# A change to a kernel

A Trainium2 kernel in Tile for eight cores. Each change is traced through the code before it is run; then its result is given, and at the end why.

## The inputs

From the reference program:

~~~python
D_MODEL = 2048
BATCH = 1
SEQ = 256
DEPTH = 1
CHUNK = 64
EPS = 1e-6
GLA_HEADS = 4
GLA_DK = 128
GLA_DV = 256
GLA_GATE_RANK = 16
GLA_GATE_TAU = 16.0
GDN_HEADS = 8
GDN_DK = 128
GDN_DV = 128
GDN_CONV = 4
MIX_WIDTH = GLA_HEADS * GLA_DV + GDN_HEADS * GDN_DV
GLA_QK = GLA_HEADS * GLA_DK
GLA_V = GLA_HEADS * GLA_DV
GDN_QK = GDN_HEADS * GDN_DK
GDN_V = GDN_HEADS * GDN_DV
SPLIT_SIZES = (GLA_QK, GLA_QK, GLA_V, GLA_GATE_RANK, GLA_V,
               GDN_QK, GDN_QK, GDN_V, GDN_HEADS, GDN_HEADS, GDN_V)
IN_COLS = sum(SPLIT_SIZES)
D_FF = ((8 * D_MODEL // 3 + 255) // 256) * 256
kernel_name = "hybrid_gla_gated_deltanet_block"
_drawn_inputs = setup_float32
def setup_float32(seed: int = 0) -> dict:
    key = jax.random.key(0)
    ks = jax.random.split(key, 20)
    f32 = jnp.float32
    def nrm(k, shape, scale):
        return jax.random.normal(k, shape, f32) * scale
    def gain(k, n):
        return 1.0 + 0.02 * jax.random.normal(k, (n,), f32)
    dt = jnp.exp(jax.random.uniform(ks[9], (GDN_HEADS,), f32, np.log(1e-3), np.log(1e-1)))
    dt_bias = dt + jnp.log(-jnp.expm1(-dt))
    return {
        "x": jax.random.normal(ks[0], (BATCH, SEQ, D_MODEL), f32),
        "attn_norm_w": gain(ks[1], D_MODEL),
        "w_in": nrm(ks[2], (D_MODEL, IN_COLS), D_MODEL ** -0.5),
        "gla_gate_w2": nrm(ks[3], (GLA_GATE_RANK, GLA_QK), GLA_GATE_RANK ** -0.5),
        "gla_gate_b": nrm(ks[4], (GLA_QK,), 0.01),
        "gla_norm_w": gain(ks[5], GLA_DV),
        "gdn_conv_w": nrm(ks[6], (GDN_CONV, 2 * GDN_QK + GDN_V), GDN_CONV ** -0.5),
        "gdn_a_log": jnp.log(jax.random.uniform(ks[7], (GDN_HEADS,), f32, 1.0, 16.0)),
        "gdn_dt_bias": dt_bias,
        "gdn_norm_w": gain(ks[8], GDN_DV),
        "w_out": nrm(ks[10], (MIX_WIDTH, D_MODEL), MIX_WIDTH ** -0.5),
        "ffn_norm_w": gain(ks[11], D_MODEL),
        "w_gate": nrm(ks[12], (D_MODEL, D_FF), D_MODEL ** -0.5),
        "w_up": nrm(ks[13], (D_MODEL, D_FF), D_MODEL ** -0.5),
        "w_down": nrm(ks[14], (D_FF, D_MODEL), D_FF ** -0.5),
        "final_norm_w": gain(ks[15], D_MODEL),
    }
def setup_float32(seed=0):
    import zlib
    import numpy as np
    out = dict(_drawn_inputs(seed))
    spreads = {}
    factors = {'gla_gate_b': 8.0,
     'gla_norm_w': 6.693,
     'gdn_norm_w': 7.032,
     'ffn_norm_w': 4.437,
     'final_norm_w': 2.746}
    for name, (base, spread) in spreads.items():
        noise = np.random.default_rng([zlib.crc32(name.encode()), seed]).standard_normal(out[name].shape)
        drawn = base * np.exp(spread * noise) if base else spread * noise
        out[name] = __import__('jax').numpy.asarray(drawn.astype(out[name].dtype))
    for name, factor in factors.items():
        out[name] = (out[name] * factor).astype(out[name].dtype)
    return out
def setup_inputs():
    return {k: jnp.asarray(v).astype(jnp.bfloat16) for k, v in setup_float32(0).items()}
~~~

## The kernel

This version passes the check below. Parts that the changes do not touch are left out, as marked.

~~~python
import numpy as np
import ml_dtypes
import concourse.bass as bass
import concourse.tile as tile
from concourse import mybir
from concourse.replica_groups import get_hbm_peer
BF = mybir.dt.bfloat16
F32 = mybir.dt.float32
ACT = mybir.ActivationFunctionType
OP = mybir.AluOpType
AX = mybir.AxisListType
ALL = ("core_a", "core_b", "hbm")
HALF = ("hbm", "core_a", "core_b")
EPS = 1e-6
NEG = -1.0e9
def input_shard_spec():
    return {
        "gdn_a_log": (ALL,),
        "gdn_dt_bias": (ALL,),
        "x": (None, None, "hbm"),
        "attn_norm_w": ("hbm",),
        "w_in": ("hbm", None),
# ... lines 23 to 32 left out
    def same(n):
        return (r // n) == (c // n)
# ... lines 35 to 50 left out
NCONST = 12
def blk(r):
    return (r % 2) * 4 + r // 2
def kernel(tc, ins, outs):
# ... lines 55 to 59 left out
    with tc.sbuf_pool(name="sb", bufs=1) as sb, tc.psum_pool(name="ps", bufs=8) as psp, tc.sbuf_pool(name="wk", bufs=2) as wk:
        def P(shape, dt=F32, name="ps"):
            return psp.tile(shape, dt, name=name, tag="ps")
        nid = [0]
        def S(shape, dt=BF, name=None, tag=None):
            nid[0] += 1
            return sb.tile(shape, dt, name=name or f"s{nid[0]}", tag=tag or f"t{nid[0]}")
# ... lines 67 to 93 left out
        for j, nm in enumerate(("bk", "bq", "bv", "av")):
# ... lines 95 to 100 left out
        def big(out, in_, lim=3):
            d = nc.sync.dma_start(out=out, in_=in_)
            bigs.append(d)
            if len(bigs) > lim + 1 and lim:
                tc.add_manual_dep(d.ins, bigs[-lim - 1].ins.name, mybir.DependencyInfo(mybir.DependencyClass.Sync, mybir.DependencyReason.DATA), reason="in flight")
            return d
        def loadw(nm, off, n, parts=1):
            wt[nm] = slot[nm]
            q = 8 // parts
            for j in range(parts):
                big(wt[nm][:, j * q:(j + 1) * q, :], win[:, j * q:(j + 1) * q, bass.ds(off, n)])
# ... lines 112 to 141 left out
        tx = {nm: S([128, 256], BF, "tx_" + nm, "tx_" + {"bz": "bk", "ag": "bq"}.get(nm, nm)) for nm in pk_}
        rx = {nm: S([128, 256], BF, "rx_" + nm) for nm in pk_}
# ... lines 144 to 146 left out
        with tc.collective(replica_groups=groups, shared_outs=[t[:] for b in bufs for t in b], sems=24) as cc:
            used = [0]
            def fl(t):
                a = t if isinstance(t, bass.AP) else t[:]
                n = len(a.shape)
                return a if n == 2 or (n == 3 and a.shape[1] == 8) else a.rearrange("p a b -> p (a b)" if n == 3 else "p r a b -> p r (a b)")
            def send(dst, src):
                sem = cc.sems[used[0]]
                used[0] += 1
                n = cc.remote_dma_broadcast_einops(fl(dst), fl(src), remote_sem=sem, repeat="R p f -> S p R f")
                cc.wait_inc(sem, n, acquire=[fl(dst)])
            def p2p(nm):
                sem = cc.sems[used[0]]
                used[0] += 1
                for arm in tc.SwitchCoreId([mybir.EngineType.Pool], n=128):
                    p = get_hbm_peer(arm.pa)
                    cc.remote_dma(rx[nm][:], tx[nm][:], remote_sem=sem, pid=p.peer_pid, routing_id=p.peer_routing_id, dma_engine_mask=p.peer_dma_mask)
                cc.wait_inc(sem, 16, acquire=[rx[nm][:]])
            body(tc, nc, S, P, wk, locals())
def body(tc, nc, S, P, wk, L):
    stc, stn = L["stc"], L["stn"]
    cst, xt, stg, albt, wt, wab, w2, xo, fwb, ins, big = (L[k] for k in "cst xt stg albt wt wab w2 xo fwb ins big".split())
    mx_s, mx_r, h_s, h_r, q_s, q_r, ff_s, ff_r, y_s, y_r, send, out = (L[k] for k in "mx_s mx_r h_s h_r q_s q_r ff_s ff_r y_s y_r send out".split())
    V, A, G, T = nc.vector, nc.scalar, nc.gpsimd, nc.tensor
    tx, rx, p2p = L["tx"], L["rx"], L["p2p"]
    idn = cst[:, IDN, :]
    def mm(o, l, r, st=True, sp=True):
        T.matmul(o, l, r, start=st, stop=sp)
    def act(o, i, f, **k):
        A.activation(out=o, in_=i, func=f, **k)
    def stt(o, a, s, b, o0, o1, **k):
        V.scalar_tensor_tensor(out=o, in0=a, scalar=s, in1=b, op0=o0, op1=o1, **k)
    def vv(o, a, b, op):
        V.tensor_tensor(o, a, b, op)
    def cp(e, o, i):
        if e:
            V.tensor_copy(out=o, in_=i)
        else:
            A.copy(out=o, in_=i)
    def colconst(v, name):
        t = S([128, 1], F32, name)
        V.memset(t[:], v)
        return t
    one1 = S([128, 128], BF, "one1")
    V.memset(one1[:], 1.0)
    def warm(p, n):
        for _ in range(n):
            mm(p, one1[:], one1[:, 0:p.shape[-1]])
# ... lines 195 to 199 left out
    c_one = colconst(1.0, "c_one")
    c_40 = colconst(40.0, "c_40")
# ... lines 202 to 211 left out
    R2 = range(2)
# ... lines 213 to 242 left out
    abp = P([128, 2, 32])
    warm(abp[:, :, :].rearrange("p a b -> p (a b)")[:, 0:64], 10)
    for i in R2:
        for k in range(8):
            mm(abp[:, i], hT[:, k, i * 128:(i + 1) * 128], wab[:, k, :], k == 0, k == 7)
# ... lines 248 to 252 left out
    nea = S([128, 1], F32, "nea")
    def diags(s):
        for j in range(4 * s, 4 * s + 4):
            V.tensor_scalar(diag[:, j, :], idn, pc[:, 16 + j:17 + j], None, OP.mult)
    def params():
        pst = P([128, 5], BF, "pst")
        T.transpose(pst[:], stn[:], idn[0:5, 0:5])
        V.tensor_copy(out=pc[:, 28:33], in_=pst[:])
    def part_items(w, sl, sink, sp=True, w_=0):
        box = {}
        def nth(k):
            def f():
                if k == 0:
                    box["p"] = P([128, 256])
                    warm(box["p"][:, 0:128], w_)
                mm(box["p"][:], w[:, k, sl], hT[:, k, :], k == 0, sp and k == 7)
                if k == 7:
                    sink(box["p"])
            return f
        return [nth(k) for k in range(8)]
    def give(nm, w_=0):
        def f(p):
            A.copy(out=tx[nm][:], in_=p[:])
            p2p(nm)
        return part_items(wt[nm], oth, f, True, w_)
    def keep(nm, post):
        box = {}
        def got():
            mm(box["p"][:], idn, rx[nm][:], False, True)
            post(box["p"])
        return part_items(wt[nm], own, lambda p: box.update(p=p), False) + [got]
    def both(nm):
        def f(p):
            vv(tx[nm][:], p[:], rsb[:], OP.mult)
            p2p(nm)
        return part_items(wt[nm], slice(0, 128), f)
    def run(items):
        for f in items:
            f()
    def pre_post(nm, dst):
        def f(p):
            t = S([128, 260], BF, "pre_" + nm)
            V.memset(t[:, 0:3], 0.0)
            vv(t[:, 3:259], p[:], rsb[:], OP.mult)
            dst[nm] = t
        return f
    def sigm(e, z):
        act(e, z, ACT.Relu, bias=c_40[:])
        act(e, e, ACT.Exp, scale=-1.0, bias=c_40[:])
        act(e, e, ACT.Ln, bias=c_one[:])
        act(e, e, ACT.Exp, scale=-1.0)
    def conv_T(pre, s):
        p = P([128, 256])
        for j in range(4):
            mm(p[:], diag[:, 4 * s + j, :], pre[:, j:j + 256], j == 0, j == 3)
        return p
    pre = {}
    run(give("bk"))
    pstc = P([128, 12], BF, "pstc")
    T.transpose(pstc[:], stc[:], idn[0:12, 0:12])
    V.tensor_copy(out=pc[:, 16:28], in_=pstc[:])
    diags(1)
    K, Q, VV = keep("bk", pre_post("bk", pre)), keep("bq", pre_post("bq", pre)), keep("bv", pre_post("bv", pre))
    run(K[:8])
    rab = S([128, 2, 33], F32, "rab")
    vv(rab[:], tab, rx["ab"][:].rearrange("p (t c) -> p t c", t=2), OP.add)
    rs = S([128, 2], F32, "rs")
    act(rs[:], rab[:, :, 32], ACT.Ln, scale=1.0 / 2048, bias=c_eps[:])
    act(rs[:], rs[:], ACT.Exp, scale=-0.5)
    act(nea[:], albt[:, 0:1], ACT.Exp)
    V.tensor_copy(out=al[:], in_=albt[:])
    V.tensor_scalar(nea[:], nea[:], -1.0, None, OP.mult)
    diags(0)
    abp = rab[:, :, 0:32].rearrange("p t (a b) -> p t a b", b=8)
    ab = S([128, 2, 2], F32, "ab")
    for i in R2:
        V.tensor_scalar(ab[:, i, :], abp[:, i, 0:2, bass.ds(pv_, 1)].rearrange("p a b -> p (a b)"), rs[:, i:i + 1], None, OP.mult)
    V.tensor_scalar(ab[:, :, 0], ab[:, :, 0], al[:, 1:2], None, OP.add)
    V.tensor_scalar(ab[:, :, 1], ab[:, :, 1], -1.0, None, OP.mult)
    sp = S([128, 2, 2], F32, "sp")
    act(sp[:], ab[:], ACT.Abs)
    act(sp[:], sp[:], ACT.Exp, scale=-1.0)
    act(sp[:], sp[:], ACT.Ln, bias=c_one[:])
    QP = give("bq")
    run(QP[:4])
    rsp = P([128, 256])
    for i in range(2):
        mm(rsp[:, i * 128:(i + 1) * 128], rs[:, i:i + 1].to_broadcast([128, 128]), idf)
    rsb = S([128, 256], F32, "rsb")
    V.tensor_copy(out=rsb[:], in_=rsp[:])
    run(QP[4:7])
    run(QP[7:])
    stt(sp[:], ab[:], 0.0, sp[:], OP.max, OP.add)
    gl = S([128, 2], F32, "gl")
    V.tensor_scalar(gl[:], sp[:, :, 0], nea[:], None, OP.mult)
    lnb = S([128, 2, 2], F32, "lnb")
    V.tensor_scalar(lnb[:, 0, :], sp[:, :, 1], -0.5, None, OP.mult)
    V.tensor_scalar(lnb[:, 1, :], sp[:, :, 1], 0.5, None, OP.mult)
    run(K[8:])
    run(Q[:4])
    kz = conv_T(pre["bk"], 1)
    cpp = P([128, 2, 2])
    mm(cpp[:, 0, :], uf, gl[:])
    mm(cpp[:, 1, :], blkf, gl[:])
    ks = S([128, 256], F32, "sg_k", "sgk")
    sigm(ks[:], kz[:])
    cc_ = S([128, 4, 2], F32, "cumc")
    V.tensor_copy(out=cc_[:, 0:2, :], in_=cpp[:])
    vv(cc_[:, 2, :], cc_[:, 0, :], lnb[:, 0, :], OP.subtract)
    vv(cc_[:, 3, :], cc_[:, 0, :], lnb[:, 0, :], OP.add)
    e3 = cc_[:, 3, :]
    e4 = S([128, 2], F32, "e4")
    vv(e4[:], cc_[:, 1, :], cc_[:, 0, :], OP.subtract)
    diags(2)
    xR = []
    def xrow(i):
        xr = P([128, 3, 128])
        for j in range(3):
            mm(xr[:, j, :], gl[:, i:i + 1].to_broadcast([128, 128]), uf, True, j == 0)
            if j:
                mm(xr[:, j, :], lnb[:, j - 1, i:i + 1].to_broadcast([128, 128]), idf, False, True)
        xR.append(xr)
    tEs = S([128, 2, 4, 128], F32, "tE", "xt")
    ex = []
    glast = S([128, 2, 2], F32, "glast")
    def decay_v(i):
        t = tEs[:, i]
        for j, m in ((1, MNS), (2, MNA), (0, MNI)):
            stt(t[:, j, :], xR[i][:, j, :], cc_[:, (0, 2, 3)[j], i:i + 1], cst[:, m, :], OP.subtract, OP.add)
    def decay_a(i):
        t = tEs[:, i]
        e = S([128, 4, 128], BF, f"ex{i}")
        act(e[:, 1, :], t[:, 1, :], ACT.Exp)
        act(e[:, 2, :], t[:, 2, :], ACT.Exp, scale=-1.0)
        ex.append((e, t))
    def decay_b(i):
        e, t = ex[i]
        act(e[:, 0, :], t[:, 0, :], ACT.Exp)
        act(e[:, 3, :], xR[i][:, 0, :], ACT.Exp)
        act(glast[:, i, :], xR[i][:, 0, 63:128:64], ACT.Exp)
    xrow(0)
    run(Q[4:8])
    BV = give("bv")
    run(BV[:7])
    decay_v(0)
    k2 = S([128, 256], BF, "k2")
    vv(k2[:], kz[:], ks[:], OP.mult)
    ksq = S([128, 256], BF, "ksq")
    vv(ksq[:], k2[:], k2[:], OP.mult)
    kn = P([128, 256])
    mm(kn[:], one1[:], ksq[:])
    xrow(1)
    rk = S([128, 256], F32, "rk", "zt_bz")
    act(rk[:], kn[:], ACT.Ln, bias=c_eps[:])
    act(rk[:], rk[:], ACT.Exp, scale=-0.5)
    decay_a(0)
    run(BV[7:])
    kT = S([128, 256], BF, "kT")
    vv(kT[:], k2[:], rk[:], OP.mult)
    MA, m8, X, offs = [], [], [], []
    def gram(i):
        t0, t1 = i * 128, (i + 1) * 128
        gp = P([128, 128])
        mm(gp[:], kT[:, t0:t1], kT[:, t0:t1])
        return gp
    def grams(i, gp):
        ma = S([128, 2, 128], BF, f"MA{i}")
        vv(ma[:], ex[i][0][:, 1:3, :], gp[:].unsqueeze(1).to_broadcast([128, 2, 128]), OP.mult)
        MA.append(ma)
        m = S([128, 2, 128], BF, f"m8{i}")
        vv(m[:], ma[:], cst[:, M8, :].unsqueeze(1).to_broadcast([128, 2, 128]), OP.mult)
        m8.append(m)
        x0 = S([128, 2, 128], BF, f"X0{i}", f"XA{i}")
        vv(x0[:], idn.unsqueeze(1).to_broadcast([128, 2, 128]), m[:], OP.subtract)
        X.append(x0)
    gps = [gram(0), gram(1)]
    decay_v(1)
    grams(0, gps[0])
    decay_a(1)
    ktp = P([128, 2, 128], BF)
    for i in R2:
        T.transpose(ktp[:, i, :], kT[:, i * 128:(i + 1) * 128], idn)
    grams(1, gps[1])
    ktok = S([128, 2, 128], BF, "ktok")
    skb = S([128, 2], F32, "skb")
    skd = S([128, 2], F32, "skd")
    hb = S([128, 2], F32, "hb")
    lrt = S([128, 2, 16], BF, "lrt")
    lrT = S([16, 256], BF, "lrT")
    A.copy(out=ktok[:], in_=ktp[:])
    def lr_tr():
        for i in R2:
            act(lrt[:, i, :], abp[:, i, 2:4, :].rearrange("p a b -> p (a b)"), ACT.Copy, scale=rs[:, i:i + 1])
        lrp = P([16, 256], BF, "lrp")
        for i in R2:
            T.transpose(lrp[:, i * 128:(i + 1) * 128], lrt[:, i, :], idn)
        A.copy(out=lrT[:], in_=lrp[:])
    def small():
        act(skb[:], e3, ACT.Exp)
        act(skd[:], e4[:], ACT.Exp)
        act(hb[:], lnb[:, 0, :], ACT.Exp)
    def kd_fin():
        for i in R2:
            act(rhs[:, i, 128:256], ktok[:, i, :], ACT.Copy, scale=skb[:, i:i + 1])
            act(kd[:, i, :], ktok[:, i, :], ACT.Copy, scale=skd[:, i:i + 1])
    run(VV[:8])
    early.__exit__(None, None, None)
    late = tc.manual_schedule(engines={mybir.EngineType.PE, mybir.EngineType.Pool})
    late.__enter__()
    rhs = S([128, 2, 256], BF, "rhs")
    kd = S([128, 2, 128], BF, "kd")
    todo = []
    def fill(n):
        while todo and (n > 0 or isinstance(todo[0], tuple)):
            f = todo.pop(0)
            if isinstance(f, tuple):
                f[0]()
            else:
                f()
                n -= 1
    qT = S([128, 256], BF, "qT")
    qsq = S([128, 256], BF, "qsq")
    vt = S([128, 2, 128], BF, "vt")
    at, qd = [None] * 2, [None] * 2
    zc = {}
    def q_conv():
        zc["q"] = conv_T(pre["bq"], 0)
        zc["qe"] = S([128, 256], F32, "sg_q", "sgq")
        sigm(zc["qe"][:], zc["q"][:])
    def q_fin():
        vv(qT[:], zc["q"][:], zc["qe"][:], OP.mult)
        G.tensor_tensor(qsq[:], qT[:], qT[:], OP.mult)
    def v_conv(i):
        if i == 0:
            zc["v"] = P([128, 2, 128])
        for j in range(4):
            mm(zc["v"][:, i, :], pre["bv"][:, i * 128 + j:i * 128 + j + 128], diag[:, 8 + j, :], j == 0, j == 3)
        if i == 1:
            zc["ve"] = S([128, 256], F32, "sg_v", "sgv")
            sigm(zc["ve"][:], zc["v"][:].rearrange("p a b -> p (a b)"))
    def v_fin():
        vv(vt[:].rearrange("p a b -> p (a b)"), zc["v"][:].rearrange("p a b -> p (a b)"), zc["ve"][:], OP.mult)
    def attn_q():
        for i in R2:
            t0, t1 = i * 128, (i + 1) * 128
            gp = P([128, 128])
            mm(gp[:], kT[:, t0:t1], qT[:, t0:t1])
            a = S([128, 128], BF, f"attn{i}")
            vv(a[:], gp[:], ex[i][0][:, 0, :], OP.mult)
            at[i] = a
            q = S([128, 128], BF, f"qd{i}")
            G.tensor_tensor(q[:], qT[:, t0:t1], ex[i][0][:, 3, :], OP.mult)
            qd[i] = q
    gk = S([128, 256], BF, "gk")
    gq = S([128, 256], BF, "gq")
    va = S([128, 2, 256], BF, "va")
    def av_items(i):
        box = {}
        def nth(k):
            def f():
                if k == 0:
                    box["p"] = P([128, 256])
                pv = box["p"]
                mm(pv[:], hT[:, k, i * 128:(i + 1) * 128], wt["av"][:, k, :], k == 0, k == 7)
                if k == 7:
                    act(tx["av"][:, i * 256:(i + 1) * 256], pv[:], ACT.Copy, scale=rs[:, i:i + 1])
                    if i == 1:
                        p2p("av")
            return f
        return [nth(k) for k in range(8)]
    def av_fin():
        for hh, o in enumerate((hv * 128, (1 - hv) * 128)):
            vv(va[:, :, hh * 128:(hh + 1) * 128], tx["av"][:].rearrange("p (i c) -> p i c", i=2)[:, :, bass.ds(o, 128)], rx["av"][:].rearrange("p (i c) -> p i c", i=2)[:, :, bass.ds(o, 128)], OP.add)
    la, cum, D = {}, {}, {}
    I16 = 1.0 / 16
    def gla_gate():
        zp = P([128, 256])
        mm(zp[:], w2[:], lrT[:])
        zz = S([128, 256], F32, "glz", "glz")
        act(zz[:], zp[:], ACT.Identity, bias=pc[:, 28:29])
        ez = S([128, 256], F32, "glez", "glez")
        act(ez[:], zp[:], ACT.Abs, bias=pc[:, 28:29])
        act(ez[:], ez[:], ACT.Exp, scale=-1.0)
        act(ez[:], ez[:], ACT.Ln, bias=c_one[:])
        la[0], la[1] = ez, zz
    def gla_gate2():
        ez, zz = la[0], la[1]
        stt(ez[:], zz[:], 0.0, ez[:], OP.min, OP.subtract)
    def gla_cum():
        c = S([128, 256], F32, "gla_cum")
        V.tensor_tensor_scan(out=c[:], data0=rmask[:], data1=la[0][:], initial=0.0, op0=OP.mult, op1=OP.add)
        c32 = c[:].rearrange("p (b t) -> p b t", t=32)
        c64 = c[:].rearrange("p (b t) -> p b t", t=64)
        dA = S([128, 256], F32, "dA", "dA")
        G.tensor_tensor(dA[:].rearrange("p (b t) -> p b t", t=32), c32, c32[:, :, 15:16].to_broadcast([128, 8, 32]), OP.subtract)
        dB = S([128, 256], F32, "dB", "dB")
        G.tensor_tensor(dB[:].rearrange("p (b t) -> p b t", t=64), c64, c64[:, :, 31:32].to_broadcast([128, 4, 64]), OP.subtract)
        dL = S([128, 256], F32, "dL")
        G.tensor_tensor(dL[:].rearrange("p (b t) -> p b t", t=64), c64[:, :, 63:64].to_broadcast([128, 4, 64]), c64, OP.subtract)
        D.update(c=c, dA=dA, dB=dB, dL=dL)
    def gla_exp():
        dB = D["dB"]
        act(dB[:], dB[:], ACT.Abs)
        for nm in ("eL", "eq", "ek", "eB"):
            D[nm] = S([128, 256], BF, nm)
        D["ec"] = S([128, 256], F32, "ec")
    def gla_ex(nm, src, sc):
        return (lambda: act(D[nm][:], D[src][:], ACT.Exp, scale=sc),)
    qA = S([128, 256], BF, "qA")
    kA = S([128, 256], BF, "kA")
    cB = S([128, 256], BF, "cB")
    qE = S([128, 256], BF, "qE")
    kD = S([128, 256], BF, "kD")
    kdt = S([128, 2, 128], BF, "kdt")
    v4 = lambda t: t[:].rearrange("p (b h t) -> p b h t", h=2, t=32)
    def gk_fin():
        vv(gk[:], tx["ak"][:], rx["ak"][:], OP.add)
        vv(kD[:], gk[:], D["eL"][:], OP.mult)
        vv(kA[:], gk[:], D["ek"][:], OP.mult)
    def gk_fin2():
        G.tensor_tensor(v4(cB)[:, :, 0, :], v4(gk)[:, :, 0, :], v4(D["eB"])[:, :, 0, :], OP.mult)
    def gq_fin():
        vv(gq[:], tx["aq"][:], rx["aq"][:], OP.add)
        vv(qA[:], gq[:], D["eq"][:], OP.mult)
        G.tensor_tensor(v4(cB)[:, :, 1, :], v4(gq)[:, :, 1, :], v4(D["eB"])[:, :, 1, :], OP.mult)
        G.tensor_tensor(qE[:], gq[:], D["ec"][:], OP.mult)
    def kd_tr():
        kdp = P([128, 2, 128], BF)
        for i in R2:
            T.transpose(kdp[:, i, :], kD[:, i * 128:(i + 1) * 128], idn)
        V.tensor_copy(out=kdt[:], in_=kdp[:])
    gsc = [None] * 2
    def gla_sc(i):
        t0, t1 = i * 128, (i + 1) * 128
        sp_ = P([128, 2, 128])
        mm(sp_[:, 0, :], kA[:, t0:t1], qA[:, t0:t1])
        mm(sp_[:, 1, :], cB[:, t0:t1], cB[:, t0:t1])
        sc0 = S([128, 2, 128], BF, f"sc0{i}")
        vv(sc0[:], sp_[:], cst[:, GD:GD + 2, :], OP.mult)
        sc = S([128, 128], BF, f"gsc{i}")
        vv(sc[:], sc0[:, 0, :], sc0[:, 1, :], OP.add)
        gsc[i] = sc
    GS = [None]
    def gla_state(n):
        i, r0 = n // 2, (n % 2) * 64
        npp = P([128, 256])
        mm(npp[:], kdt[r0:r0 + 64, i, :], va[r0:r0 + 64, i, :])
        Sn = S([128, 256], BF, f"GS{n + 1}")
        if n == 0:
            V.tensor_copy(out=Sn[:], in_=npp[:])
        else:
            stt(Sn[:], GS[n][:], D["ec"][:, n * 64 + 63:n * 64 + 64], npp[:], OP.mult, OP.add)
        GS.append(Sn)
    ola = [None] * 2
    def gla_o(i):
        op = P([128, 2, 128])
        for hh in range(2):
            mm(op[:, hh, :], va[:, i, hh * 128:(hh + 1) * 128], gsc[i][:], True, False)
            for c in range(2):
                n = 2 * i + c
                if n:
                    mm(op[:, hh, c * 64:c * 64 + 64], GS[n][:, hh * 128:(hh + 1) * 128], qE[:, n * 64:n * 64 + 64], False, c == 1)
        ola[i] = op
    gates = {}
    def gate_post(nm):
        def f(p):
            zt = S([128, 256], F32, "zt_" + nm, {"bz": "zt_bz", "ag": "sgv"}[nm])
            vv(zt[:], p[:], rsb[:], OP.mult)
            e = S([128, 256], F32, "e_" + nm, {"bz": "sbr", "ag": None}[nm])
            sigm(e[:], zt[:])
            gates[nm] = (zt, e)
        return f
    wcols = {"bz": 30, "ag": 29}
    def gate_fin(nm):
        zt, e = gates[nm]
        stt(zt[:], zt[:], pc[:, wcols[nm]:wcols[nm] + 1], e[:], OP.mult, OP.mult)
    def fin_a(s, i):
        if s:
            o = wk.tile([128, 128], BF, name="osq", tag="osq")
            act(o[:], ogp[i][:], ACT.Square)
            return [(ones[:], o[:]), (onesq[:], qsq[:, i * 128:i * 128 + 128])]
        o = wk.tile([128, 2, 128], BF, name="osq2", tag="osq2")
        act(o[:], ola[i][:], ACT.Square)
        return [(ones2[:], o[:, 0, :]), (ones2[:], o[:, 1, :])]
    vpp = {}
    def fin_b(s, i, sqs):
        vpp[s, i] = P([128, 128])
        for j, (l, r_) in enumerate(sqs):
            mm(vpp[s, i][:], l, r_, j == 0, j == 1)
    rst = {}
    def fin_c(s, i):
        rst[s, i] = wk.tile([128, 128], F32, name="rst", tag="rst")
        act(rst[s, i][:], vpp[s, i][:], ACT.Ln, bias=(c_beps if s else c_geps)[:])
        act(rst[s, i][:], rst[s, i][:], ACT.Exp, scale=-0.5)
    def fin_d(s, i):
        r = rst[s, i]
        vv(r[:], r[:], gates["bz" if s else "ag"][0][:, i * 128:(i + 1) * 128], OP.mult)
        vv(mx_s[i][s][:], ogp[i][:] if s else ola[i][:, 0, :], r[:], OP.mult)
        send(mx_r[i][s], mx_s[i][s])
    ogp = []
    Z, AG = keep("bz", gate_post("bz")), keep("ag", gate_post("ag"))
    fq = {}
    def one(f):
        return (f,)
    def gfin(f, *a):
        return (lambda: f(*a),)
    AK, AQ, BZ, BG, VA0, VA1 = both("ak"), both("aq"), give("bz"), give("ag"), av_items(0), av_items(1)
    todo += AK[:6] + [Q[8], one(small)] + AK[6:] + [lr_tr, one(lambda: decay_b(0)), one(lambda: decay_b(1)), params, one(kd_fin), q_conv] + AQ + VV[8:] + [gla_gate, lambda: v_conv(0), lambda: v_conv(1)] + BG[:3] + [(q_fin,), attn_q, (gla_gate2,), (gla_cum,)] + BG[3:]
    todo += [(v_fin,), (gla_exp,), gla_ex("eL", "dL", I16), gla_ex("ek", "dA", -I16)]
    todo += VA0[:4] + [gla_ex("eq", "dA", I16)] + VA0[4:] + [(gk_fin,)] + VA1[:2] + [gla_ex("eB", "dB", -I16)] + VA1[2:4] + [gla_ex("ec", "c", I16)] + VA1[4:6] + [(gk_fin2,), (gq_fin,)] + VA1[6:] + [kd_tr]
    todo += BZ + [lambda: gla_sc(0), lambda: gla_sc(1)] + AG + [(av_fin,), lambda: gla_state(0), lambda: gla_state(1)] + Z[:3] + [one(lambda: gate_fin("ag")), lambda: gla_state(2)] + Z[3:5]
    todo += [lambda: gla_o(0), one(lambda: fq.update(a=fin_a(0, 0))), lambda: gla_o(1), one(lambda: fq.update(b=fin_a(0, 1))), lambda: fin_b(0, 0, fq["a"]), gfin(fin_c, 0, 0), lambda: fin_b(0, 1, fq["b"]), gfin(fin_c, 0, 1), gfin(fin_d, 0, 0)]
    todo += Z[5:] + [gfin(fin_d, 0, 1)]
    for i in R2:
        o = []
        for k in (O16, O32, O64):
            t = S([128, 128], BF, f"off{k}{i}")
            G.tensor_tensor(t[:], MA[i][:, 1, :], cst[:, k, :], OP.mult)
            o.append(t)
        offs.append(o)
    F = 2
    m2, m4 = [], []
    for i in R2:
        fill(F)
        p2 = P([128, 2, 128])
# ... lines 678 to 680 left out
        cp(i, t[:], p2[:])
        m2.append(t)
    for i in R2:
        fill(F)
        p4 = P([128, 4, 128])
# ... lines 686 to 691 left out
        cp(i, t[:], p4[:])
        m4.append(t)
    for i in R2:
        fill(F)
        p8 = P([128, 2, 128])
# ... lines 697 to 701 left out
        if i:
            vv(t[:], p8[:], m4[i][:, 2:4, :], OP.add)
        else:
            A.copy(out=t[:], in_=p8[:])
        X[i] = t
    for lv in range(3):
        last = lv == 2
        zs = []
        for i in R2:
            fill(F)
            pz = P([128, 128])
            mm(pz[:], offs[i][lv][:], X[i][:, 0, :])
            z = S([128, 128], BF, f"zz{lv}{i}")
            if i:
                V.tensor_copy(out=z[:], in_=pz[:])
            else:
                act(z[:], pz[:], ACT.Copy, scale=-1.0)
            zs.append(z)
        for i in R2:
            fill(F)
            n = 1 if last else 2
            pw = P([128, 2, 128])
            if not i:
                mm(pw[:, 0:n, :], idn, X[i][:, 0:n, :], True, False)
            mm(pw[:, 0, :], X[i][:, 1, :], zs[i][:], i == 1, last or i == 1)
            if not last:
                mm(pw[:, 1, :], zs[i][:], X[i][:, 1, :], i == 1, True)
            t = S([128, 2, 128], BF, f"X{3 + lv}{i}", f"X{'ABC'[lv]}{i}")
            if i:
                vv(t[:, 0:n, :], X[i][:, 0:n, :], pw[:, 0:n, :], OP.subtract)
            else:
                A.copy(out=t[:, 0:n, :], in_=pw[:, 0:n, :])
            X[i] = t
    F = 4
    for i in R2:
        V.tensor_scalar(rhs[:, i, 0:128], vt[:, i, :], hb[:, i:i + 1], None, OP.mult)
    Ss = [None]
    uws = []
    for i in R2:
        fill(F)
        up = P([128, 256])
        mm(up[:], X[i][:, 0, :], rhs[:, i, :])
        uw = S([128, 256], BF, f"uw{i}")
        if i:
            V.tensor_scalar(uw[:], up[:], hb[:, i:i + 1], None, OP.mult)
        else:
            act(uw[:], up[:], ACT.Copy, scale=hb[:, i:i + 1])
        uws.append(uw)
    WqT = []
    for i in R2:
        fill(F)
        wq = P([128, 128])
        mm(wq[:], uws[i][:, 128:256], at[i][:])
        t = S([128, 128], BF, f"WqT{i}")
        vv(t[:], qd[i][:], wq[:], OP.subtract)
        WqT.append(t)
    McT = [None]
    for n in (1, 2):
        i, r0 = n // 2, (n % 2) * 64
        pm = P([128, 128])
        mm(pm[:], uws[i][r0:r0 + 64, 128:256], kd[r0:r0 + 64, i, :])
        t = S([128, 128], BF, f"McT{n}")
        stt(t[:], idn, glast[:, i, n % 2:n % 2 + 1], pm[:], OP.mult, OP.subtract)
        McT.append(t)
    for n in range(3):
        fill(F)
        i, r0 = n // 2, (n % 2) * 64
        np_ = P([128, 128])
        mm(np_[:], kd[r0:r0 + 64, i, :], uws[i][r0:r0 + 64, 0:128], True, n == 0)
        if n > 0:
            mm(np_[:], McT[n][:], Ss[n][:], False, True)
        Sn = S([128, 128], BF, f"Sb{n + 1}")
        cp(n % 2, Sn[:], np_[:])
        Ss.append(Sn)
    for i in R2:
        fill(F)
        op = P([128, 128])
        mm(op[:], uws[i][:, 0:128], at[i][:], True, False)
        for c in range(2):
            n = 2 * i + c
            if n:
                mm(op[:, c * 64:c * 64 + 64], Ss[n][:], WqT[i][:, c * 64:c * 64 + 64], False, c == 1)
        ogp.append(op)
    fill(len(todo))
    gate_fin("bz")
    wo = S([128, 16, 256], BF, "wo", "xt")
    wov = ins["w_out"][:, :].rearrange("(k p) c -> p k c", p=128)
    for j in range(4):
        big(wo[:, 4 * j:4 * j + 4, :], wov[:, 4 * j:4 * j + 4, :])
    wg0 = [S([128, 16, 384], BF, f"{w}0") for w in ("w_gate", "w_up")]
    w1 = S([128, 16, 2, 320], BF, "wgu1", "W1")
    wsrc = [ins[w][:, :].rearrange("(k p) c -> p k c", p=128) for w in ("w_gate", "w_up")]
    for w in range(2):
        for q in range(4):
            big(wg0[w][:, 4 * q:4 * q + 4, :], wsrc[w][:, 4 * q:4 * q + 4, 0:384], 3)
    sq2 = [fin_a(1, i) for i in R2]
    for i in R2:
        fin_b(1, i, sq2[i])
    for i in R2:
        fin_c(1, i)
    for i in R2:
        fin_d(1, i)
    ht, rs2, rs2b, hFs = [], [], [], []
    wps = []
    for i in R2:
        p = P([128, 2, 128])
        warm(p[:, 0, :], 12)
        for b in range(2):
            mm(p[:, b, :], xo[:, i, b * 128:(b + 1) * 128], idn, b == 0, False)
        for b in range(2):
            for r in range(8):
                mm(p[:, b, :], wo[:, r, b * 128:(b + 1) * 128], mx_r[i][0][:, r, :], False, False)
        wps.append(p)
    for i in R2:
        p = wps[i]
        for b in range(2):
            for r in range(8):
                mm(p[:, b, :], wo[:, 8 + r, b * 128:(b + 1) * 128], mx_r[i][1][:, r, :], False, b == 1 and r == 7)
        hw = V.tensor_tensor(h_s[i][:], p[:], pc[:, 31:33].unsqueeze(2).to_broadcast([128, 2, 128]), OP.mult)
        send(h_r[i], h_s[i])
        hF = S([128, 2, 128], F32, f"hF{i}", ["glz", "glez"][i])
        A.copy(out=hF[:], in_=p[:])
        hFs.append(hF)
    for i in R2:
        pt = P([128, 256])
        for b in range(2):
            T.transpose(pt[:, b * 128:(b + 1) * 128], hFs[i][:, b, :], idf)
        hj = S([128, 256], BF, f"hj{i}")
        act(hj[:], pt[:], ACT.Square, accum_out=q_s[i][:])
        send(q_r[i], q_s[i])
        h = S([128, 256], F32, f"ht{i}", ["sgk", "sgq"][i])
        V.tensor_copy(out=h[:], in_=pt[:])
        ht.append(h)
    for w in range(2):
        for q in range(4):
            d = big(w1[:, 4 * q:4 * q + 4, w, :], wsrc[w][:, 4 * q:4 * q + 4, 384:704], 3)
            tc.add_manual_dep(d.ins, hw.ins.name, mybir.DependencyInfo(mybir.DependencyClass.Sync, mybir.DependencyReason.DATA), reason="after the sends")
    wd = S([128, 8, 5, 256], BF, "wd", "W2")
    wdh = S([128, 4, 256], BF, "wdh", "junk")
    wdv = ins["w_down"][:, :].rearrange("(r f) c -> r f c", r=8)
    for r in range(8):
        big(wd[:, r, :, :], wdv[r, 0:640, :].rearrange("(j p) c -> p j c", p=128), 2)
    for par in range(2):
        big(wdh[par * 64:par * 64 + 64], wdv[par:8:2, 640:704, :].rearrange("r p c -> p r c"), 2)
    def rms2(i):
        r2 = S([128, 1], F32, f"rs2{i}")
        V.tensor_reduce(out=r2[:], in_=q_r[i][:].rearrange("p r t -> p t r"), axis=AX.X, op=OP.add)
        V.tensor_scalar(r2[:], r2[:], 1.0 / 2048, EPS, OP.mult, OP.add)
        G.tensor_tensor(r2[:], r2[:], nhalf[:, 0:1], OP.pow)
        rp = P([128, 128])
        mm(rp[:], r2[:].to_broadcast([128, 128]), idf)
        rb = S([128, 128], F32, f"rs2b{i}")
        V.tensor_copy(out=rb[:], in_=rp[:])
        rs2.append(r2)
        rs2b.append(rb)
    for i in R2:
        V.memset(ff_s[i][1][64:128, 2, :], 0.0)
        pend = []
        for j in range(6):
            n = 128 if j < 5 else 64
            p = P([128, 2, 128])
            if i == 0 and j == 3:
                wt5 = S([128, 16, 128], BF, "wt5", "hT")
                for w in range(2):
                    G.tensor_copy(out=wt5[:, :, w * 64:w * 64 + 64], in_=w1[:, :, w, 256:320])
            if j < 5:
                for w in range(2):
                    for k in range(16):
                        kk = 2 * blk(k // 2) + k % 2
                        lw = wg0[w][:, kk, j * 128:(j + 1) * 128] if j < 3 else w1[:, kk, w, (j - 3) * 128:(j - 2) * 128]
                        mm(p[:, w, :], lw, h_r[i][:, k // 2, k % 2, :], k == 0, k == 15)
            else:
                for k in range(16):
                    mm(p[:, 0, :], wt5[:, 2 * blk(k // 2) + k % 2, :], h_r[i][:, k // 2, k % 2, :], k == 0, k == 15)
            pend.append((j, n, p))
            if j == 0:
                continue
# ... lines 879 to 881 left out
            for j, n, p in pend:
                t = wk.tile([128, 128], F32, name="gt", tag="gt")
                vv(t[0:n, :], p[0:n, 0, :], rb[0:n, :], OP.mult)
                si = A.activation(out=t[0:n, :], in_=t[0:n, :], func=ACT.Silu)
                vv(ff_s[i][j // 3][0:n, j % 3, :], t[0:n, :], p[:, 1, :] if j < 5 else p[64:128, 0, :], OP.mult)
                if j % 3 == 2:
                    send(ff_r[i][j // 3], ff_s[i][j // 3])
            pend = []
    pl = A.preload_act_table_set("natural_log_exp_and_others")
    if pl is not None:
        tc.add_manual_dep(pl.ins, si.ins.name, mybir.DependencyInfo(mybir.DependencyClass.NoSync, mybir.DependencyReason.DATA), reason="after silu")
    late.__exit__(None, None, None)
    tail = tc.manual_schedule(engines={mybir.EngineType.PE, mybir.EngineType.Pool, mybir.EngineType.DVE, mybir.EngineType.Activation})
    tail.__enter__()
    yo2 = S([128, 2, 8, 256], BF, "yo", "hT")
    pieces = [(0, 0, 256), (1, 0, 128), (1, 128, 256)]
    pks = {}
    def down_mm(t, start):
        i, c0, c1 = pieces[t]
        p = P([128, 256])
        for j in range(5):
            for r in range(8):
                mm(p[:, 0:c1 - c0], ff_r[i][j // 3][:, r, j % 3, :], wd[:, r, j, c0:c1], j + r == 0, False)
        if c0 == 0:
            pks[i] = S([128, 4, 128], BF, f"pk{i}", ["glz", "glez"][i])
# ... lines 907 to 911 left out
    def down_out(t, p):
        i, c0, c1 = pieces[t]
        n = c1 - c0
        yt = S([128, n], F32, f"yt{t}", ["dA", "dB", "dL"][t])
        stt(yt[:], p[:, 0:n], rs2[i][:], ht[i][:, c0:c1], OP.mult, OP.add)
        yj = S([128, n], BF, f"yj{t}", "yj")
        zq = S([128, 1], F32, f"zq{t}")
        act(yj[:], yt[:], ACT.Square, accum_out=zq[:])
        vv(y_s[t][:, 0:n], yt[:], fwb[:, c0:c1], OP.mult)
        V.tensor_copy(out=y_s[t][:, n:n + 1], in_=zq[:])
        vv(y_s[t][:, n + 1:n + 2], zq[:], y_s[t][:, n:n + 1], OP.subtract)
        send(y_r[t], y_s[t])
    r3 = [S([128, 1], F32, f"rs3{i}") for i in R2]
    r3b = S([128, 1], F32, "rs3b")
    def rms3(i):
        act(r3[i][:], r3[i][:], ACT.Ln, scale=1.0 / 2048, bias=c_eps[:])
        act(r3[i][:], r3[i][:], ACT.Exp, scale=-0.5)
    def ssum(o, t, n):
        V.tensor_reduce(out=o[:], in_=y_r[t][:, :, n:n + 2], axis=AX.XY, op=OP.add)
    def ov(i, q0, q1):
        return out[0, i * 128:(i + 1) * 128, :].rearrange("p (e x) -> p e x", e=2)[:, :, q0 * 256:q1 * 256]
    def yo(i, q0, q1):
        return yo2[:, i].rearrange("p (e q) b -> p e (q b)", e=2)[:, :, q0 * 256:q1 * 256]
    def scale(e, t, q0, q1):
        i, c0, c1 = pieces[t]
        o = yo2[:, i, :, c0:c1].rearrange("p (e q) b -> p q e b", e=2)[:, q0:q1]
        a = y_r[t][:, 2 * q0:2 * q1, 0:c1 - c0].rearrange("p (q e) b -> p q e b", e=2)
        if e:
            V.tensor_scalar(o, a, r3[i][:], None, OP.mult)
        else:
            act(o, a, ACT.Copy, scale=r3[i][:])
# ... lines 943 to 966 left out
~~~

## The check

Each version is built for the chip and then run in the instruction-level simulator with its race detector on. The run must end, and the outputs must be finite and agree with the reference within bounds. A version can fail by a data race, a semaphore race, a deadlock, NaN or inf, wrong values, a read of memory that it has not written, or a refusal by the build. The simulator fills memory that was never written with NaN and refuses most reads of bytes that still belong to an earlier tile. Tile gives a tile its slot at its first write; tiles of one tag take their slots in the order in which the code first writes them, while other ready work may be reordered; a deadlock over slots is found when the kernel is built.

## Change 1, to the kernel above

~~~diff
--- before.py
+++ after.py
@@ -301,8 +301,9 @@
         act(e, e, ACT.Exp, scale=-1.0, bias=c_40[:])
         act(e, e, ACT.Ln, bias=c_one[:])
         act(e, e, ACT.Exp, scale=-1.0)
-    def conv_T(pre, s):
+    def conv_T(pre, s, w_=0):
         p = P([128, 256])
+        warm(p[:, 0:128], w_)
         for j in range(4):
             mm(p[:], diag[:, 4 * s + j, :], pre[:, j:j + 256], j == 0, j == 3)
         return p
@@ -322,7 +323,6 @@
     act(nea[:], albt[:, 0:1], ACT.Exp)
     V.tensor_copy(out=al[:], in_=albt[:])
     V.tensor_scalar(nea[:], nea[:], -1.0, None, OP.mult)
-    diags(0)
     abp = rab[:, :, 0:32].rearrange("p t (a b) -> p t a b", b=8)
     ab = S([128, 2, 2], F32, "ab")
     for i in R2:
@@ -342,15 +342,16 @@
     V.tensor_copy(out=rsb[:], in_=rsp[:])
     run(QP[4:7])
     run(QP[7:])
+    run(K[8:])
     stt(sp[:], ab[:], 0.0, sp[:], OP.max, OP.add)
     gl = S([128, 2], F32, "gl")
     V.tensor_scalar(gl[:], sp[:, :, 0], nea[:], None, OP.mult)
     lnb = S([128, 2, 2], F32, "lnb")
     V.tensor_scalar(lnb[:, 0, :], sp[:, :, 1], -0.5, None, OP.mult)
     V.tensor_scalar(lnb[:, 1, :], sp[:, :, 1], 0.5, None, OP.mult)
-    run(K[8:])
+    diags(0)
     run(Q[:4])
-    kz = conv_T(pre["bk"], 1)
+    kz = conv_T(pre["bk"], 1, 4)
     cpp = P([128, 2, 2])
     mm(cpp[:, 0, :], uf, gl[:])
     mm(cpp[:, 1, :], blkf, gl[:])
@@ -393,12 +394,12 @@
     xrow(0)
     run(Q[4:8])
     BV = give("bv")
-    run(BV[:7])
-    decay_v(0)
+    run(BV[:4])
     k2 = S([128, 256], BF, "k2")
     vv(k2[:], kz[:], ks[:], OP.mult)
     ksq = S([128, 256], BF, "ksq")
     vv(ksq[:], k2[:], k2[:], OP.mult)
+    decay_v(0)
     kn = P([128, 256])
     mm(kn[:], one1[:], ksq[:])
     xrow(1)
@@ -406,7 +407,7 @@
     act(rk[:], kn[:], ACT.Ln, bias=c_eps[:])
     act(rk[:], rk[:], ACT.Exp, scale=-0.5)
     decay_a(0)
-    run(BV[7:])
+    run(BV[4:])
     kT = S([128, 256], BF, "kT")
     vv(kT[:], k2[:], rk[:], OP.mult)
     MA, m8, X, offs = [], [], [], []
@@ -451,16 +452,13 @@
         act(skb[:], e3, ACT.Exp)
         act(skd[:], e4[:], ACT.Exp)
         act(hb[:], lnb[:, 0, :], ACT.Exp)
-    def kd_fin():
-        for i in R2:
-            act(rhs[:, i, 128:256], ktok[:, i, :], ACT.Copy, scale=skb[:, i:i + 1])
-            act(kd[:, i, :], ktok[:, i, :], ACT.Copy, scale=skd[:, i:i + 1])
+    rhs = S([128, 2, 256], BF, "rhs")
+    kd = S([128, 2, 128], BF, "kd")
+    kdf = [(lambda o=o, sc=sc, i=i: act(o[:, i], ktok[:, i, :], ACT.Copy, scale=sc[:, i:i + 1])) for i in R2 for o, sc in ((rhs[:, :, 128:256], skb), (kd, skd))]
     run(VV[:8])
     early.__exit__(None, None, None)
-    late = tc.manual_schedule(engines={mybir.EngineType.PE, mybir.EngineType.Pool})
+    late = tc.manual_schedule(engines={mybir.EngineType.PE, mybir.EngineType.Pool, mybir.EngineType.DVE, mybir.EngineType.Activation})
     late.__enter__()
-    rhs = S([128, 2, 256], BF, "rhs")
-    kd = S([128, 2, 128], BF, "kd")
     todo = []
     def fill(n):
         while todo and (n > 0 or isinstance(todo[0], tuple)):
@@ -478,7 +476,12 @@
     def q_conv():
         zc["q"] = conv_T(pre["bq"], 0)
         zc["qe"] = S([128, 256], F32, "sg_q", "sgq")
-        sigm(zc["qe"][:], zc["q"][:])
+        act(zc["qe"][:], zc["q"][:], ACT.Relu, bias=c_40[:])
+    def sg(nm):
+        def f(j):
+            e = zc[nm + "e"][:]
+            act(e, e, (ACT.Exp, ACT.Ln, ACT.Exp)[j], **(dict(scale=-1.0, bias=c_40[:]), dict(bias=c_one[:]), dict(scale=-1.0))[j])
+        return [(lambda j=j: f(j),) for j in range(3)]
     def q_fin():
         vv(qT[:], zc["q"][:], zc["qe"][:], OP.mult)
         G.tensor_tensor(qsq[:], qT[:], qT[:], OP.mult)
@@ -489,7 +492,7 @@
             mm(zc["v"][:, i, :], pre["bv"][:, i * 128 + j:i * 128 + j + 128], diag[:, 8 + j, :], j == 0, j == 3)
         if i == 1:
             zc["ve"] = S([128, 256], F32, "sg_v", "sgv")
-            sigm(zc["ve"][:], zc["v"][:].rearrange("p a b -> p (a b)"))
+            act(zc["ve"][:], zc["v"][:].rearrange("p a b -> p (a b)"), ACT.Relu, bias=c_40[:])
     def v_fin():
         vv(vt[:].rearrange("p a b -> p (a b)"), zc["v"][:].rearrange("p a b -> p (a b)"), zc["ve"][:], OP.mult)
     def attn_q():
@@ -532,9 +535,11 @@
         act(zz[:], zp[:], ACT.Identity, bias=pc[:, 28:29])
         ez = S([128, 256], F32, "glez", "glez")
         act(ez[:], zp[:], ACT.Abs, bias=pc[:, 28:29])
-        act(ez[:], ez[:], ACT.Exp, scale=-1.0)
-        act(ez[:], ez[:], ACT.Ln, bias=c_one[:])
         la[0], la[1] = ez, zz
+    def gla_g1():
+        act(la[0][:], la[0][:], ACT.Exp, scale=-1.0)
+    def gla_g2():
+        act(la[0][:], la[0][:], ACT.Ln, bias=c_one[:])
     def gla_gate2():
         ez, zz = la[0], la[1]
         stt(ez[:], zz[:], 0.0, ez[:], OP.min, OP.subtract)
@@ -565,17 +570,18 @@
     kD = S([128, 256], BF, "kD")
     kdt = S([128, 2, 128], BF, "kdt")
     v4 = lambda t: t[:].rearrange("p (b h t) -> p b h t", h=2, t=32)
-    def gk_fin():
-        vv(gk[:], tx["ak"][:], rx["ak"][:], OP.add)
-        vv(kD[:], gk[:], D["eL"][:], OP.mult)
-        vv(kA[:], gk[:], D["ek"][:], OP.mult)
-    def gk_fin2():
-        G.tensor_tensor(v4(cB)[:, :, 0, :], v4(gk)[:, :, 0, :], v4(D["eB"])[:, :, 0, :], OP.mult)
-    def gq_fin():
-        vv(gq[:], tx["aq"][:], rx["aq"][:], OP.add)
-        vv(qA[:], gq[:], D["eq"][:], OP.mult)
-        G.tensor_tensor(v4(cB)[:, :, 1, :], v4(gq)[:, :, 1, :], v4(D["eB"])[:, :, 1, :], OP.mult)
-        G.tensor_tensor(qE[:], gq[:], D["ec"][:], OP.mult)
+    gkf = [
+        lambda: vv(gk[:], tx["ak"][:], rx["ak"][:], OP.add),
+        lambda: vv(kD[:], gk[:], D["eL"][:], OP.mult),
+        lambda: vv(kA[:], gk[:], D["ek"][:], OP.mult),
+        lambda: G.tensor_tensor(v4(cB)[:, :, 0, :], v4(gk)[:, :, 0, :], v4(D["eB"])[:, :, 0, :], OP.mult),
+    ]
+    gqf = [
+        lambda: vv(gq[:], tx["aq"][:], rx["aq"][:], OP.add),
+        lambda: vv(qA[:], gq[:], D["eq"][:], OP.mult),
+        lambda: G.tensor_tensor(v4(cB)[:, :, 1, :], v4(gq)[:, :, 1, :], v4(D["eB"])[:, :, 1, :], OP.mult),
+        lambda: G.tensor_tensor(qE[:], gq[:], D["ec"][:], OP.mult),
+    ]
     def kd_tr():
         kdp = P([128, 2, 128], BF)
         for i in R2:
@@ -619,7 +625,8 @@
             zt = S([128, 256], F32, "zt_" + nm, {"bz": "zt_bz", "ag": "sgv"}[nm])
             vv(zt[:], p[:], rsb[:], OP.mult)
             e = S([128, 256], F32, "e_" + nm, {"bz": "sbr", "ag": None}[nm])
-            sigm(e[:], zt[:])
+            zc[nm + "e"] = e
+            act(e[:], zt[:], ACT.Relu, bias=c_40[:])
             gates[nm] = (zt, e)
         return f
     wcols = {"bz": 30, "ag": 29}
@@ -657,12 +664,25 @@
     def gfin(f, *a):
         return (lambda: f(*a),)
     AK, AQ, BZ, BG, VA0, VA1 = both("ak"), both("aq"), give("bz"), give("ag"), av_items(0), av_items(1)
-    todo += AK[:6] + [Q[8], one(small)] + AK[6:] + [lr_tr, one(lambda: decay_b(0)), one(lambda: decay_b(1)), params, one(kd_fin), q_conv] + AQ + VV[8:] + [gla_gate, lambda: v_conv(0), lambda: v_conv(1)] + BG[:3] + [(q_fin,), attn_q, (gla_gate2,), (gla_cum,)] + BG[3:]
-    todo += [(v_fin,), (gla_exp,), gla_ex("eL", "dL", I16), gla_ex("ek", "dA", -I16)]
-    todo += VA0[:4] + [gla_ex("eq", "dA", I16)] + VA0[4:] + [(gk_fin,)] + VA1[:2] + [gla_ex("eB", "dB", -I16)] + VA1[2:4] + [gla_ex("ec", "c", I16)] + VA1[4:6] + [(gk_fin2,), (gq_fin,)] + VA1[6:] + [kd_tr]
-    todo += BZ + [lambda: gla_sc(0), lambda: gla_sc(1)] + AG + [(av_fin,), lambda: gla_state(0), lambda: gla_state(1)] + Z[:3] + [one(lambda: gate_fin("ag")), lambda: gla_state(2)] + Z[3:5]
-    todo += [lambda: gla_o(0), one(lambda: fq.update(a=fin_a(0, 0))), lambda: gla_o(1), one(lambda: fq.update(b=fin_a(0, 1))), lambda: fin_b(0, 0, fq["a"]), gfin(fin_c, 0, 0), lambda: fin_b(0, 1, fq["b"]), gfin(fin_c, 0, 1), gfin(fin_d, 0, 0)]
-    todo += Z[5:] + [gfin(fin_d, 0, 1)]
+    def weave(pe, free):
+        free = [f if isinstance(f, tuple) else (f,) for f in free]
+        o, k = [], 0
+        for n_, f in enumerate(pe):
+            o.append(f)
+            while k < len(free) and k * len(pe) < (n_ + 1) * len(free):
+                o.append(free[k])
+                k += 1
+        return o + free[k:]
+    db = [lambda i=i: decay_b(i) for i in R2]
+    todo += [Q[8]] + AK[:2] + [VV[8], one(small)] + AK[2:4] + [q_conv] + weave(AK[4:] + [lambda: v_conv(0), lambda: v_conv(1)] + AQ[:2], sg("q")) + [one(q_fin)]
+    todo += [lr_tr] + weave(AQ[2:] + [params], sg("v") + [db[0], db[1]]) + [one(v_fin), attn_q, gla_gate]
+    todo += weave(BG, [gla_g1, gla_g2, gla_gate2, kdf[0], gla_cum, kdf[1], kdf[2]])
+    todo += weave(VA0 + VA1, [kdf[3], gkf[0], gqf[0], gla_exp, gla_ex("eL", "dL", I16), gla_ex("ek", "dA", -I16), gkf[1], gla_ex("eq", "dA", I16), gkf[2], gla_ex("eB", "dB", -I16), gqf[1], gla_ex("ec", "c", I16), gkf[3], gqf[2], gqf[3]])
+    todo += BZ[:4] + [kd_tr] + BZ[4:] + AG[:4] + [lambda: gla_sc(0)] + AG[4:8] + [lambda: gla_sc(1), one(av_fin), AG[8]]
+    todo += weave(Z[:4] + [lambda: gla_state(0)] + Z[4:8] + [lambda: gla_state(1), Z[8]], sg("ag")) + [one(lambda: gate_fin("ag")), lambda: gla_state(2)]
+    todo += weave([lambda: gla_o(0), lambda: gla_o(1)], sg("bz"))
+    todo += [one(lambda: fq.update(a=fin_a(0, 0))), one(lambda: fq.update(b=fin_a(0, 1))), lambda: fin_b(0, 0, fq["a"]), lambda: fin_b(0, 1, fq["b"])]
+    todo += [gfin(fin_c, 0, 0), gfin(fin_c, 0, 1), gfin(fin_d, 0, 0), gfin(fin_d, 0, 1)]
     for i in R2:
         o = []
         for k in (O16, O32, O64):
@@ -732,7 +752,7 @@
             else:
                 A.copy(out=t[:, 0:n, :], in_=pw[:, 0:n, :])
             X[i] = t
-    F = 4
+    F = 5
     for i in R2:
         V.tensor_scalar(rhs[:, i, 0:128], vt[:, i, :], hb[:, i:i + 1], None, OP.mult)
     Ss = [None]
@@ -794,6 +814,9 @@
     for w in range(2):
         for q in range(4):
             big(wg0[w][:, 4 * q:4 * q + 4, :], wsrc[w][:, 4 * q:4 * q + 4, 0:384], 3)
+    for w in range(2):
+        for q in range(4):
+            big(w1[:, 4 * q:4 * q + 4, w, :], wsrc[w][:, 4 * q:4 * q + 4, 384:704], 2)
     sq2 = [fin_a(1, i) for i in R2]
     for i in R2:
         fin_b(1, i, sq2[i])
@@ -832,15 +855,13 @@
         h = S([128, 256], F32, f"ht{i}", ["sgk", "sgq"][i])
         V.tensor_copy(out=h[:], in_=pt[:])
         ht.append(h)
-    for w in range(2):
-        for q in range(4):
-            d = big(w1[:, 4 * q:4 * q + 4, w, :], wsrc[w][:, 4 * q:4 * q + 4, 384:704], 3)
-            tc.add_manual_dep(d.ins, hw.ins.name, mybir.DependencyInfo(mybir.DependencyClass.Sync, mybir.DependencyReason.DATA), reason="after the sends")
     wd = S([128, 8, 5, 256], BF, "wd", "W2")
     wdh = S([128, 4, 256], BF, "wdh", "junk")
     wdv = ins["w_down"][:, :].rearrange("(r f) c -> r f c", r=8)
     for r in range(8):
-        big(wd[:, r, :, :], wdv[r, 0:640, :].rearrange("(j p) c -> p j c", p=128), 2)
+        d = big(wd[:, r, :, :], wdv[r, 0:640, :].rearrange("(j p) c -> p j c", p=128), 2)
+        if r < 4:
+            tc.add_manual_dep(d.ins, hw.ins.name, mybir.DependencyInfo(mybir.DependencyClass.Sync, mybir.DependencyReason.DATA), reason="after the sends")
     for par in range(2):
         big(wdh[par * 64:par * 64 + 64], wdv[par:8:2, 640:704, :].rearrange("r p c -> p r c"), 2)
     def rms2(i):
~~~

### Trace

1. The hunks in order.
   - `conv_T` gains `w_`, which warms columns 0:128 of its own `ps` tile.
   - `diags(0)` moves below the `lnb` writes, and `run(K[8:])` moves above `stt(sp...)`.
   - `kz` gets four warm matmuls.
   - `BV` splits at 4 instead of 7, and `decay_v(0)` goes after `ksq`.
   - `kd_fin` becomes the list `kdf`, and `rhs`/`kd` are created before `early` exits.
   - `late` now fixes DVE and Activation order too.
   - The sigmoids of q, v, ag and bz, and the steps of `gla_gate`, `gk_fin` and `gq_fin`, become separate items.
   - `weave` interleaves lists, and `todo` is rewritten.
   - The second `F` goes from 4 to 5.
   - `w1` loads (tag `W1`) move before `sq2` with limit 2. The dependency on `hw` moves to `wd` loads with r<4.

2. Warm matmuls. `warm(p[:, 0:128], w_)` issues matmuls with start and stop true, operands `one1[:]` and `one1[:, 0:128]`, both written earlier by memset. Does the warm value leak into the convolution? The j=0 matmul covers all 256 columns with start true. The Trainium skill's PSUM page says such a matmul clears the written bits of its bank and quadrants and overwrites, and matmuls complete in program order. The warm values vanish.

3. Early moves. `K[8]` runs `got`, which adds `rx["bk"]`, then `pre_post` reads `rsb`. `rsb` is written from `rsp` before `run(QP[4:7])`, so it exists. The bk send lies in `run(give("bk"))`, so no core waits before sending. `diags(0)` writes diag 0..3 from `pc[:, 16:20]`, filled from `pstc`; its first reader is `q_conv`, much later. `kz` uses diag 4..7 from `diags(1)`. `decay_v(0)` reads `xR[0]` from `xrow(0)` and `cc_`, both above, and precedes `decay_a(0)`. Every producer still stands above its consumer.

4. Early PSUM slots, eight. At `xrow(1)` the live tiles are Q's box, `kz` until `k2`, xr0, BV's box, `kn` and xr1: at most six. Then BV, `kz` and `kn` end; two `gram` tiles and `ktp` join Q, xr0 and xr1, again six. At the start of `late`, Q, VV, xr0 and xr1 are held: four.

5. With PE, Pool, DVE and ACT all in code order, is anything read in code before it is written? The non-tuple items must be counted.
   - `Q[8]` 1, `AK[:2]` 3, `VV[8]` 4, `AK[2:4]` 6, `q_conv` 7, first weave of 8 to 15.
   - `lr_tr` 16, weave of 7 to 23, `attn_q` 24, `gla_gate` 25.
   - BG to 33, VA0+VA1 to 49, BZ and `kd_tr` to 58.
   - AG with two `gla_sc` to 69, weave of 11 to 80, `gla_state(2)` 81.
   - Two `gla_o` 83, two `fin_b` 85.
   
   The fills with F=2 are six plus twelve, so 36 items are gone before the `vt` product. The F=5 fills reach 41 and 46 for `up`, 51 and 56 for `wq`, 71 after the states, 76 and 81 at `op`; `fill(len(todo))` drains the rest.

6. Do the chain's inputs fall inside those counts? `small` sits after item 4, so `hb` and `skb` exist. `v_fin` precedes item 24, so `vt` exists at 36. `kdf[0..2]` lie within BG, by 33. For `kdf[3]`, `weave` with 16 PE items and 15 free items tests 0<15 after the first, so it follows item 34. Hence both halves of `rhs`, and `kd`, are written before `up` and `np_`. `attn_q` at 24 supplies `at` and `qd`; the two `decay_b` calls are in the weave ending at 23, so `ex` columns 0 and 3 and `glast` are ready.

7. First weave by hand: eight PE items and three q steps. The test 0<3 places `sg("q")[0]` after item one; 8<9 places the second after item three; 16<18 places the third after item six. `q_conv` created `zc["qe"]` and its Relu before, and `q_fin` comes after. `sg("v")` begins after `v_conv(1)` made `zc["ve"]`. Keys `"age"` and `"bze"` are set in `gate_post` by `AG[8]` and `Z[8]`, each ahead of its weave; names are resolved when called. The split steps keep `sigm`'s order Relu, Exp, Ln, Exp with the same constants.

8. GLA chain. `params` precedes `gla_gate`, which reads `pc[:, 28:29]`; `lr_tr` gave `lrT`. Within BG the order is `gla_g1`, `gla_g2`, `gla_gate2`, then `gla_cum`. In the VA weave, `eL` precedes `gkf[1]`, `eq` and `ek` precede `gqf[1]` and `gkf[2]`, `eB` precedes `gkf[3]` and `gqf[2]`, and `ec` precedes `gqf[3]`. `av_fin` precedes all `gla_state` calls, `kd_tr` follows `kD`, and `gla_state(2)` appends `GS[3]` before `gla_o(1)`. `gate_fin("ag")` follows all three ag steps and `fin_d(0, *)` comes last. No value is used early.

9. Late slots: could a fixed order fill the eight PSUM slots? After `VV[8]`, the tiles are xr0, xr1, AK's box; then q, v and AQ's box give at most five, and the chain adds one at a time. Later peak: two `ola`, two `vpp`, two `ogp`, which is six; Z's box ended at `Z[8]`. In `wk`, two `osq2` and two `rst` are live together, matching `bufs=2`. Shared SBUF tags: `sgv` (`ve` ends at `v_fin`, `zt_ag` begins at `AG[8]`), `zt_bz` (`rk` ends at `kT`), `sgq`, `glz`, `glez` follow code order. Any earlier holder of `sbr` would be in lines left out.

10. Cross-core order. The peer sends after `ab` stay bk, bq, bv, ak, aq, ag, av, bz; `used[0]` is counted while the one program is traced, so it picks the same semaphore on every core. Each `rx` read stands behind its own core's send: `gkf[0]` after AK, `AG[8]` after BG, `Z[8]` after BZ. DVE waiting in order for a peer therefore never holds back that peer's needed send. `tx_bz` reuses `tx_bk`, long finished.

11. Weight loads. `w1` writes now wait on the old `W1` holder, whose declaration is left out; weight reads printed here all end with `fill(len(todo))`, before these loads. The `big` dependency points only to earlier loads: `bigs[-3]` at limit 2. `wd` r<4 waits on `hw`, defined in the loop above; `hw` needs `wo` and `mx_r`, not `wd`. No cycle forms. FFN readers of `w1` are later and tracked.

12. Operands: ACT and DVE read PSUM or SBUF, Pool operands `gk`, `gq`, `D[...]`, `cB` are all in SBUF, which respects the Trainium skill's rule that GpSimd has no PSUM access. `o[:, i]` of `rhs[:, :, 128:256]` is [128,128], as is `ktok[:, i, :]`. No new storage tag appears.

13. Weighing. The riskiest change is the rewritten `todo`, where a writing item put too late would leave its reader unwritten bytes, or could block under the fixed DVE and ACT order. Its tightest spot is `kdf[3]`, closed by its place after item 34 against first use after 41. Residual doubt rests on left-out lines around `early` and the FFN loop. The forecast is that the version passes.

Verdict before the run: it passes the check (chance of passing: 85 in 100).

### Result

The version passed the check.

## Why change 1 passed

A near version read memory that it had not written, or went out of bounds:

~~~text
concourse.bass_interp.WorkerFailure: Worker process crashed during simulation: 1 (exit code 1), 2 (exit code 1), 3 (exit code 1), 4 (exit code 1), 5 (exit code 1), 6 (exit code 1), 7 (exit code 1), 8 (exit code 1)
Worker 1 raised RuntimeError: Attempt to read data for sbuf tensor ex1_1010 (id: 101) accessed memory that's uninitialized
(The other workers' errors are in this exception's `raised`, and on stderr.)
~~~

From that version to this one:

~~~diff
--- before.py
+++ after.py
@@ -676,6 +676,6 @@
     db = [lambda i=i: decay_b(i) for i in R2]
     todo += [Q[8]] + AK[:2] + [VV[8], one(small)] + AK[2:4] + [q_conv] + weave(AK[4:] + [lambda: v_conv(0), lambda: v_conv(1)] + AQ[:2], sg("q")) + [one(q_fin)]
-    todo += [lr_tr] + weave(AQ[2:] + [params], sg("v")) + [one(db[0]), attn_q, one(v_fin), gla_gate]
-    todo += weave(BG, [gla_g1, gla_g2, gla_gate2, kdf[0], gla_cum, kdf[1], db[1], kdf[2]])
+    todo += [lr_tr] + weave(AQ[2:] + [params], sg("v") + [db[0], db[1]]) + [one(v_fin), attn_q, gla_gate]
+    todo += weave(BG, [gla_g1, gla_g2, gla_gate2, kdf[0], gla_cum, kdf[1], kdf[2]])
     todo += weave(VA0 + VA1, [kdf[3], gkf[0], gqf[0], gla_exp, gla_ex("eL", "dL", I16), gla_ex("ek", "dA", -I16), gkf[1], gla_ex("eq", "dA", I16), gkf[2], gla_ex("eB", "dB", -I16), gqf[1], gla_ex("ec", "c", I16), gkf[3], gqf[2], gqf[3]])
     todo += BZ[:4] + [kd_tr] + BZ[4:] + AG[:4] + [lambda: gla_sc(0)] + AG[4:8] + [lambda: gla_sc(1), one(av_fin), AG[8]]
~~~

The place where the near version broke is the pair `decay_b(1)` and `attn_q`. `decay_b` writes columns 0 and 3 of `ex1` (`act(e[:, 0, :], ...)` and `act(e[:, 3, :], ...)`). `attn_q` reads both columns for both values of `i`: `vv(a[:], gp[:], ex[i][0][:, 0, :], OP.mult)` and the Pool product for `qd`. `decay_a` writes only columns 1 and 2.

The passing line is `weave(AQ[2:] + [params], sg("v") + [db[0], db[1]]) + [one(v_fin), attn_q, gla_gate]`. `weave` appends all its free items before it returns, so both calls are issued before `attn_q`. With 7 PE and 5 free items, `db[1]` follows the sixth PE item (28 < 30), which is item 22 of `todo`; `attn_q` is item 24.

The near version put only `db[0]` ahead of `attn_q` and placed `db[1]` in the later `BG` weave. There the read of `ex1` stands in the code before its writes, so no dependency can make the read wait for them. The message names `ex1_1010` as uninitialized. The message names no instruction, so the reader may be either `i = 1` product of `attn_q`: the DVE one on column 0 or the Pool one on column 3. The deciding rule comes from the code: the write must stand before the read in trace order.

On a chip. No chip run of this version is shown, and a pass in the simulator leaves that open.

The trace in hindsight. The forecast was right. Step 6 decided it: "the two `decay_b` calls are in the weave ending at 23", ahead of `attn_q` at 24. The item counts, the weave positions and the fill totals 36, 41, 46, 51, 56, 71, 76 and 81 recount correctly.

Step 13 is false in "Its tightest spot is `kdf[3]`". That item writes half 1 of `kd`; it follows item 34 and is first needed after 56, not 41, by the `McT` matmul with `n = 2` (`up` reads `rhs`, not `kd`). `decay_b(1)` follows item 22 and is needed at item 24.

Steps 9 and 11 rested partly on left-out lines, for an earlier holder of `sbr`, if any, and for that of `W1`. The pass shows no fault there in the simulator. It also settles there the doubts about `early` and the FFN loop.

To carry over. When closures that write parts of one tile are moved within a work list, check for each half and each column that the writing closure is listed before every closure that reads it, as `decay_b(1)` must be before `attn_q`.
